# Moving the per-layer embedding product earlier, to replace the TensorE warm-up matmuls around routing

A Trainium2 kernel in Tile, reviewed for correctness before it was run.

## The reference

~~~python
import jax, jax.numpy as jnp
from jax import lax
import numpy as np
D_MODEL = 1024
BATCH = 1
SEQ = 512
DEPTH = 2
GRID_W = 64
NA_HEADS = 8
NA_HEAD_DIM = 64
NA_WIN_ROWS = 8
NA_WIN_COLS = 16
NA_WIDTH = NA_HEADS * NA_HEAD_DIM
MLA_HEADS = 8
MLA_Q_RANK = 384
MLA_KV_RANK = 256
MLA_NOPE_DIM = 64
MLA_ROPE_DIM = 32
MLA_V_DIM = 64
MLA_WIDTH = MLA_HEADS * MLA_V_DIM
ROPE_BASE = 10000.0
Q_BLOCK = 128
N_EXPERTS = 16
EC_CAPACITY = 2
EXPERT_FF = 1024
PLE_DIM = 256
RMS_EPS = 1e-6
IN_SPLITS = [NA_WIDTH, NA_WIDTH, NA_WIDTH, MLA_Q_RANK, MLA_KV_RANK, MLA_ROPE_DIM, D_MODEL, D_MODEL]
IN_COLS = sum(IN_SPLITS)
IN_CUTS = [int(c) for c in np.cumsum(IN_SPLITS)[:-1]]
kernel_name = "hybrid_na_mla_ec_moe_encoder"
def rmsnorm(x, g):
    xf = x.astype(jnp.float32)
    y = xf * lax.rsqrt(jnp.mean(xf * xf, axis=-1, keepdims=True) + RMS_EPS)
    return (y * g.astype(jnp.float32)).astype(x.dtype)
def rope(x, pos):
    dim = x.shape[-1]
    half = dim // 2
    freqs = 1.0 / (ROPE_BASE ** (jnp.arange(0, dim, 2, dtype=jnp.float32) / dim))
    ang = pos.astype(jnp.float32)[:, None] * freqs[None, :]
    shape = (ang.shape[0],) + (1,) * (x.ndim - 3) + (half,)
    cos = jnp.cos(ang).reshape(shape).astype(x.dtype)
    sin = jnp.sin(ang).reshape(shape).astype(x.dtype)
    x1, x2 = x[..., :half], x[..., half:]
    return jnp.concatenate([x1 * cos - x2 * sin, x2 * cos + x1 * sin], axis=-1)
def rope2d(x, rows_pos, cols_pos):
    half = x.shape[-1] // 2
    return jnp.concatenate([rope(x[..., :half], rows_pos), rope(x[..., half:], cols_pos)], axis=-1)
def neighbourhood_attention(q, k, v, rpb):
    B, S, H, d = q.shape
    rows = S // GRID_W
    kh = min(NA_WIN_ROWS, rows)
    kw = NA_WIN_COLS
    scale = d ** -0.5
    qg = q.reshape(B, rows, GRID_W, H, d).transpose(1, 0, 2, 3, 4)
    kg = k.reshape(B, rows, GRID_W, H, d)
    vg = v.reshape(B, rows, GRID_W, H, d)
    col = jnp.arange(GRID_W)
    col_start = jnp.clip(col - kw // 2, 0, GRID_W - kw)
    col_idx = col_start[:, None] + jnp.arange(kw)[None, :]
    col_bias_idx = col_idx - col[:, None] + (NA_WIN_COLS - 1)
    def row_block(args):
        r, q_row = args
        r0 = jnp.clip(r - kh // 2, 0, rows - kh)
        k_rows = lax.dynamic_slice_in_dim(kg, r0, kh, axis=1)
        v_rows = lax.dynamic_slice_in_dim(vg, r0, kh, axis=1)
        k_win = k_rows[:, :, col_idx]
        v_win = v_rows[:, :, col_idx]
        row_bias_idx = r0 + jnp.arange(kh) - r + (NA_WIN_ROWS - 1)
        bias = rpb[:, row_bias_idx][:, :, col_bias_idx]
        bias = bias.transpose(0, 2, 1, 3).astype(jnp.float32)
        s = jnp.einsum('bqhd,bkqjhd->bhqkj', q_row, k_win).astype(jnp.float32) * scale + bias[None]
        pr = jax.nn.softmax(s.reshape(B, H, GRID_W, kh * kw), axis=-1)
        pr = pr.reshape(B, H, GRID_W, kh, kw).astype(v.dtype)
        return jnp.einsum('bhqkj,bkqjhd->bqhd', pr, v_win)
    out = lax.map(row_block, (jnp.arange(rows), qg))
    return out.transpose(1, 0, 2, 3, 4).reshape(B, S, H * d)
def latent_attention(q_lat, kv_lat, k_rope, q_norm, wq_up, kv_norm, wkv_up, rows_pos, cols_pos):
    B, S, _ = q_lat.shape
    H = MLA_HEADS
    q = (rmsnorm(q_lat, q_norm) @ wq_up).reshape(B, S, H, MLA_NOPE_DIM + MLA_ROPE_DIM)
    q_nope, q_pe = q[..., :MLA_NOPE_DIM], q[..., MLA_NOPE_DIM:]
    q_pe = rope2d(q_pe, rows_pos, cols_pos)
    kv = (rmsnorm(kv_lat, kv_norm) @ wkv_up).reshape(B, S, H, MLA_NOPE_DIM + MLA_V_DIM)
    k_nope, v = kv[..., :MLA_NOPE_DIM], kv[..., MLA_NOPE_DIM:]
    k_pe = rope2d(k_rope, rows_pos, cols_pos)
    k = jnp.concatenate([k_nope, jnp.broadcast_to(k_pe[:, :, None, :], (B, S, H, MLA_ROPE_DIM))], axis=-1)
    qf = jnp.concatenate([q_nope, q_pe], axis=-1)
    dqk = MLA_NOPE_DIM + MLA_ROPE_DIM
    scale = dqk ** -0.5
    nb = S // Q_BLOCK
    qb = qf.reshape(B, nb, Q_BLOCK, H, dqk).transpose(1, 0, 2, 3, 4)
    def block(qblk):
        s = jnp.einsum('bqhd,bkhd->bhqk', qblk, k).astype(jnp.float32) * scale
        pr = jax.nn.softmax(s, axis=-1).astype(v.dtype)
        return jnp.einsum('bhqk,bkhv->bqhv', pr, v)
    out = lax.map(block, qb)
    return out.transpose(1, 0, 2, 3, 4).reshape(B, S, H * MLA_V_DIM)
def expert_choice_moe(h, w_router, w1, w3, w2):
    B, S, D = h.shape
    cap = EC_CAPACITY * S // N_EXPERTS
    logits = jnp.einsum('bsd,de->bse', h, w_router).astype(jnp.float32)
    aff = jax.nn.softmax(logits, axis=-1)
    vals, idx = lax.top_k(aff.transpose(0, 2, 1), cap)
    bidx = jnp.arange(B)[:, None, None]
    xg = h[bidx, idx]
    h1 = jnp.einsum('becd,edf->becf', xg, w1)
    h3 = jnp.einsum('becd,edf->becf', xg, w3)
    out = jnp.einsum('becf,efd->becd', jax.nn.silu(h1) * h3, w2)
    out = out * vals.astype(h.dtype)[..., None]
    return jnp.zeros_like(h).at[bidx, idx].add(out)
def setup_inputs(seed: int = 0) -> dict:
    key = jax.random.key(seed)
    ks = jax.random.split(key, 24)
    def nrm(k, shape, scale):
        return jax.random.normal(k, shape, jnp.float32) * scale
    def gain(k, shape):
        return 1.0 + 0.01 * jax.random.normal(k, shape, jnp.float32)
    L, D = DEPTH, D_MODEL
    return {
        "x": nrm(ks[0], (BATCH, SEQ, D), 1.0),
        "p": nrm(ks[1], (DEPTH, BATCH, SEQ, PLE_DIM), 1.0),
        "norm_mix": gain(ks[2], (L, D)),
        "w_in": nrm(ks[3], (L, D, IN_COLS), D ** -0.5),
        "na_rpb": nrm(ks[4], (L, NA_HEADS, 2 * NA_WIN_ROWS - 1, 2 * NA_WIN_COLS - 1), 0.02),
        "mla_q_norm": gain(ks[5], (L, MLA_Q_RANK)),
        "mla_wq_up": nrm(ks[6], (L, MLA_Q_RANK, MLA_HEADS * (MLA_NOPE_DIM + MLA_ROPE_DIM)), MLA_Q_RANK ** -0.5),
        "mla_kv_norm": gain(ks[7], (L, MLA_KV_RANK)),
        "mla_wkv_up": nrm(ks[8], (L, MLA_KV_RANK, MLA_HEADS * (MLA_NOPE_DIM + MLA_V_DIM)), MLA_KV_RANK ** -0.5),
        "w_na_o": nrm(ks[9], (L, NA_WIDTH, D), NA_WIDTH ** -0.5),
        "w_mla_o": nrm(ks[10], (L, MLA_WIDTH, D), MLA_WIDTH ** -0.5),
        "w_out": nrm(ks[11], (L, D, D), D ** -0.5),
        "norm_moe": gain(ks[12], (L, D)),
        "w_router": nrm(ks[13], (L, D, N_EXPERTS), D ** -0.5),
        "moe_w1": nrm(ks[14], (L, N_EXPERTS, D, EXPERT_FF), D ** -0.5),
        "moe_w3": nrm(ks[15], (L, N_EXPERTS, D, EXPERT_FF), D ** -0.5),
        "moe_w2": nrm(ks[16], (L, N_EXPERTS, EXPERT_FF, D), EXPERT_FF ** -0.5),
        "norm_ple": gain(ks[17], (L, D)),
        "ple_gate_w": nrm(ks[18], (L, D, D), D ** -0.5),
        "ple_w": nrm(ks[19], (L, PLE_DIM, D), PLE_DIM ** -0.5),
        "norm_final": gain(ks[20], (D,)),
    }
def reference(x, p, norm_mix, w_in, na_rpb, mla_q_norm, mla_wq_up, mla_kv_norm, mla_wkv_up,
              w_na_o, w_mla_o, w_out, norm_moe, w_router, moe_w1, moe_w3, moe_w2,
              norm_ple, ple_gate_w, ple_w, norm_final):
    B, S, D = x.shape
    t = jnp.arange(S)
    rows_pos = t // GRID_W
    cols_pos = t % GRID_W
    for i in range(DEPTH):
        h = rmsnorm(x, norm_mix[i])
        proj = h @ w_in[i]
        na_q, na_k, na_v, q_lat, kv_lat, k_rope, gate_a, gate_b = jnp.split(proj, IN_CUTS, axis=-1)
        y_a = neighbourhood_attention(na_q.reshape(B, S, NA_HEADS, NA_HEAD_DIM),
                                      na_k.reshape(B, S, NA_HEADS, NA_HEAD_DIM),
                                      na_v.reshape(B, S, NA_HEADS, NA_HEAD_DIM),
                                      na_rpb[i]) @ w_na_o[i]
        y_b = latent_attention(q_lat, kv_lat, k_rope, mla_q_norm[i], mla_wq_up[i],
                               mla_kv_norm[i], mla_wkv_up[i], rows_pos, cols_pos) @ w_mla_o[i]
        merged = jax.nn.sigmoid(gate_a) * y_a + jax.nn.sigmoid(gate_b) * y_b
        x = x + merged @ w_out[i]
        x = x + expert_choice_moe(rmsnorm(x, norm_moe[i]), w_router[i], moe_w1[i], moe_w3[i], moe_w2[i])
        ple_gate = jax.nn.sigmoid(rmsnorm(x, norm_ple[i]) @ ple_gate_w[i])
        x = x + ple_gate * (p[i] @ ple_w[i])
    return rmsnorm(x, norm_final)
_drawn_inputs = setup_inputs
def setup_inputs(seed=0):
    import zlib
    import numpy as np
    out = dict(_drawn_inputs(seed))
    spreads = {}
    factors = {'norm_mix': 8.0,
     'na_rpb': 8.0,
     'mla_q_norm': 8.0,
     'mla_kv_norm': 8.0,
     'norm_moe': 4.176,
     'norm_ple': 185.445,
     'norm_final': 200.0}
    for name, (base, spread) in spreads.items():
        noise = np.random.default_rng([zlib.crc32(name.encode()), seed]).standard_normal(out[name].shape)
        drawn = base * np.exp(spread * noise) if base else spread * noise
        out[name] = __import__('jax').numpy.asarray(drawn.astype(out[name].dtype))
    for name, factor in factors.items():
        out[name] = (out[name] * factor).astype(out[name].dtype)
    return out
~~~

## The kernel before

This version passed the check below.

Parts that the change does not touch are left out, as marked.

~~~python
from contextlib import ExitStack
import ml_dtypes
import numpy as np
import concourse.bass as bass
import concourse.tile as tile
from concourse import mybir
from concourse._compat import with_exitstack
F32 = mybir.dt.float32
F32R = mybir.dt.float32r
I32 = mybir.dt.int32
BF16 = mybir.dt.bfloat16
AF = mybir.ActivationFunctionType
ALU = mybir.AluOpType
AX = mybir.AxisListType
PSUM = bass.MemoryType.PSUM
P = 128
D = 1024
S = 512
NE = 16
CAP = 64
NEARLY = 6
ONE = 4
NA_ = 6
RING = 15
BLOCKED = 4
EARLY_END = ONE * 8 + min(ONE, BLOCKED) * 4 - 4
GATHER_B = 7
PLE_AT = 11
SPL = 3
GTB = 1
S0B = 2
H0 = 4
PT = 3
PP = 3
LAST_POOL = (0, 1, 2, 3, 4, 5, 6, 7)
EF = 3
CHAIN = 18
START = 11
WARM = (16, 8, 3)
HP = True
ON_POOL = (0, 1, 2, 3, 4, 5, 6, 7)
OHB = 3
OVER = (6, 4, 4, 4)
GATED = (3, 6)
GW, GH = 64, 8
EPS = 1e-6
WIN = ((0, 192), (64, 256), (192, 256), (320, 192))
MARGIN = (0, 64, 64, 64)
NCH = (2, 3, 3, 2)
FIRST = (0, 0, 1, 2)
BOFF = (0, 192, 192, 448)
SLOT = {(0, 0): 0, (0, 1): 1, (1, 0): 2, (1, 1): 3, (1, 2): 4, (2, 1): 5, (2, 2): 6, (2, 3): 7, (3, 2): 8, (3, 3): 9}
@with_exitstack
def trunk(ctx, tc, a, out, L=2, dbg=None):
    nc = tc.nc
    ve, sc, gp, pe = nc.vector, nc.scalar, nc.gpsimd, nc.tensor
    dma = nc.sync.dma_start
    const = ctx.enter_context(tc.tile_pool(name="const", bufs=1))
    small = ctx.enter_context(tc.tile_pool(name="small", bufs=6))
    s8 = ctx.enter_context(tc.tile_pool(name="s8", bufs=15))
    psA = ctx.enter_context(tc.tile_pool(name="psA", bufs=3, space=PSUM))
    psS = ctx.enter_context(tc.tile_pool(name="psS", bufs=2, space=PSUM))
    psT = ctx.enter_context(tc.tile_pool(name="psT", bufs=2, space=PSUM))
    psO = ctx.enter_context(tc.tile_pool(name="psO", bufs=1, space=PSUM))
    def slot(dt=F32, shape=(P, 4, S)):
        return s8.tile(list(shape), dt, tag="s8", name="s8")
    x = const.tile([P, 4, D], F32, name="x")
    def load_x(c):
        dma(x[:, c, :], a["x"][c * P:(c + 1) * P, :])
    load_x(0)
    def load(name):
        t = const.tile(list(a[name].shape), F32, name=name)
        dma(t, a[name])
        return t
    ident = load("ident")
    def acopy(o, i, scale=1.0):
        sc.activation(o, i, AF.Copy, scale=scale)
    def bc(ap, n):
        return ap.unsqueeze(2).to_broadcast([P, ap.shape[1], n])
    def rstd_of(ss, n, width, scale=1.0):
        with tc.high_priority() if HP else ExitStack():
            return rstd_of_(ss, n, width, scale)
    def rstd_of_(ss, n, width, scale):
        h = small.tile([P, n], F32, tag="rs_h", name="rs_h")
        f = -0.5 / 1.5 ** 6 / scale ** 2
        ve.tensor_scalar(h, ss, f / width, f * EPS, ALU.mult, ALU.add)
        y = small.tile([P, n], F32, tag="rs_y", name="rs_y")
        t = small.tile([P, n], F32, tag="rs_t", name="rs_t")
        a_ = small.tile([P, n], F32, tag="rs_a", name="rs_a")
        def step(t):
            if n == 1:
                ve.scalar_tensor_tensor(t, y, y, h, ALU.mult, ALU.mult)
            else:
                ve.tensor_tensor(t, y, y, ALU.mult)
                ve.tensor_tensor(t, t, h, ALU.mult)
# ... lines 96 to 99 left out
        step(t)
        ve.scalar_tensor_tensor(y, t, 2 / 3, y, ALU.add, ALU.mult)
        return y
    def warm(n, after):
        if n:
            ps = psA.tile([P, S], F32, tag="A", name="warm")
            with tc.issue_after(after.ins):
                for _ in range(n):
                    pe.matmul(ps[:, 0:P], ident, x[:, 0, 0:P], start=True, stop=True)
    def split(ps, h, lo):
        acopy(h, ps)
        ve.tensor_sub(lo, ps, h.bitcast(F32))
    def mm3(ps, pairs):
        n = 3 * len(pairs)
        i = 0
        for (sh, sl), (mh, ml) in pairs:
            for s_, m_ in ((sh, mh), (sh, ml), (sl, mh)):
                pe.matmul(ps, s_, m_, start=(i == 0), stop=(i == n - 1))
                i += 1
    first = True
    for l in range(L):
        w_in = a["w_in"][l]
        wst = ExitStack()
        wp = wst.enter_context(tc.tile_pool(name=f"w{l}", bufs=3, reuse_waits="tile"))
        def load_w(src, kc, n):
            raw = wp.tile([P, kc, n], F32, tag="raw", bufs=2, name="raw")
            d = dma(raw, src.rearrange("(k p) n -> p k n", p=P))
            wh = wp.tile([P, kc, n], F32R, tag="wh", name="wh")
            wl = wp.tile([P, kc, n], F32R, tag="wl", name="wl")
            acopy(wh, raw)
            ve.tensor_sub(wl, raw, wh.bitcast(F32))
            return wh, wl, d
        hh = [slot(F32R) for _ in range(2)]
        hl = [slot(F32R) for _ in range(2)]
        hT_h = [hh[k // 4][:, k % 4, :] for k in range(8)]
        hT_l = [hl[k // 4][:, k % 4, :] for k in range(8)]
        with tc.tile_pool(name=f"n{l}", bufs=2, side="right", reuse_waits="tile") as np_:
            grow = np_.tile([P, D], F32, bufs=1, name="grow")
            dma(grow, a["g_mix"][l])
            for c in range(4):
                if first and c:
                    load_x(c)
                ss = small.tile([P, 1], F32, tag="ss", name="ss")
                xn = np_.tile([P, D], F32, tag="xn", name="xn")
                sc.activation(xn, x[:, c, :], AF.Square, accum_out=ss)
                r = rstd_of(ss, 1, D)
                ve.scalar_tensor_tensor(xn, x[:, c, :], r, grow, ALU.mult, ALU.mult)
                cs_ = slice(c * P, (c + 1) * P)
                for q in range(2):
                    ps = psT.tile([P, 4, P], F32, tag="T", name="tp")
                    for k in range(4):
                        pe.transpose(ps[:, k, :], xn[:, (4 * q + k) * P:(4 * q + k + 1) * P], ident)
                    split(ps, hh[q][:, :, cs_], hl[q][:, :, cs_])
        if first:
            first = False
            gains, lgains, iota, wr = (load(n) for n in ("gains", "lgains", "iota", "w_router"))
        def w_cols(c0, n):
            return [load_w(w_in[i * 512:(i + 1) * 512, c0:c0 + n], 4, n) for i in range(2)]
        def tok_proj(c0, n, sink):
            w = w_cols(c0, n)
            for cc in range(2):
                ps = psA.tile([P, 2, 256], F32, tag="A", name="tokp")
# ... lines 162 to 166 left out
        def wide(tiles, sh, sl, names):
            ps = [(psA if c < 3 else psS).tile([P, S], F32, tag="A" if c < 3 else "S", name=names) for c in range(4)]
# ... lines 169 to 178 left out
        def t_proj(c0, sink):
            w = w_cols(c0, 256)
            for j in range(2):
                ps = psA.tile([P, S], F32, tag="A", name="tp_")
# ... lines 183 to 186 left out
        vp = vt.enter_context(tc.tile_pool(name=f"ql{l}", bufs=1, side="right", reuse_waits="tile"))
        lt = ExitStack()
        lp = lt.enter_context(tc.tile_pool(name=f"lat{l}", bufs=1, side="right", reuse_waits="tile"))
        lat = lp.tile([P, 4, 704], F32, name="lat")
        tq = lp.tile([P, 2, S], F32, name="tq")
        dma(tq, a["tq"])
        tk = lp.tile([P, 4, 2, 32], F32, name="tk")
# ... lines 194 to 217 left out
        ss = small.tile([P, 8], F32, tag="ss8", name="ss8")
        for c in range(4):
            junk = psS.tile([P, 384], F32, tag="S", name="junk")
            sc.activation(junk, lat[:, c, 0:384], AF.Square, accum_out=ss[:, c:c + 1])
            junk = psS.tile([P, 256], F32, tag="S", name="junk")
# ... lines 223 to 226 left out
        kr = lp.tile([P, 4, 4, 32], F32, name="kr")
        t0 = kr[:, :, 0, :]
        t1 = lp.tile([P, 4, 32], F32, name="t1")
# ... lines 230 to 239 left out
        for k in range(5):
            ps = psT.tile([P, S], F32, tag="T", name="tp")
# ... lines 242 to 246 left out
        krT = psT.tile([P, S], F32, tag="T", name="krT")
# ... lines 248 to 252 left out
        ql = [None] * H0 + [vp.tile([P, S], F32R, name=f"ql{h}") for h in range(H0, 8)]
        for g in range(4):
            w = load_w(a["wq_up"][l][:, g * 256:(g + 1) * 256], 3, 256)
            for j in range(2):
                ps = psA.tile([P, S], F32, tag="A", name="qup")
# ... lines 258 to 268 left out
        kl = [None] * H0 + [vp.tile([P, S], F32R, name=f"kl{h}") for h in range(H0, 4)] + [ks_[:, h, :] for h in range(4)]
# ... lines 270 to 277 left out
        for g in range(2):
            w = load_w(a["wkv_up"][l][:, g * 256:(g + 1) * 256], 2, 256)
            for j in range(2):
                ps = psA.tile([P, S], F32, tag="A", name="kup")
# ... lines 282 to 291 left out
        for g in range(2):
            w = load_w(a["wkv_up"][l][:, 512 + g * 256:512 + (g + 1) * 256], 2, 256)
            for cc in range(2):
                ps = psA.tile([P, 2, 256], F32, tag="A", name="vup")
# ... lines 296 to 305 left out
        with tc.tile_pool(name=f"mla{l}", bufs=2, side="right", reuse_waits="tile") as ap_:
            for pr in range(4):
                for half in range(2):
                    pts = []
                    for hh_ in range(2):
                        h = 2 * pr + hh_
                        pt = ap_.tile([P, 4, 256], F32, tag="pt", bufs=PT, name="pt")
                        for cc in range(2):
                            c = 2 * half + cc
                            s = psS.tile([P, S], F32, tag="S", name="s")
# ... lines 316 to 320 left out
                            nm = small.tile([P, 1], F32, tag="nm", name="nm")
                            ve.tensor_reduce(nm, s, AX.X, ALU.max, negate=True)
                            sm = small.tile([P, 1], F32, tag="sm", name="sm")
                            pr_ = ap_.tile([P, S], F32, tag="p", bufs=PP, name="p")
                            sc.activation(pr_, s, AF.Exp, bias=nm, accum_out=sm)
                            rs = small.tile([P, 1], F32, tag="rs", name="rs")
                            ve.reciprocal(rs, sm)
                            gp.tensor_scalar(pr_, pr_, rs, 1.0, ALU.mult, ALU.mult)
                            tp = psT.tile([P, 4, P], F32, tag="T", name="tp")
# ... lines 330 to 333 left out
                    o = psO.tile([P, 256], F32, tag="O", name="o")
# ... lines 335 to 349 left out
        mp = mt.enter_context(tc.tile_pool(name=f"m{l}", bufs=3, side="right", reuse_waits="tile"))
        with tc.tile_pool(name=f"na{l}", bufs=2, side="right", reuse_waits="tile") as ap_:
            pad = [ap_.tile([P, NCH[c] * P], F32, tag=f"pad{c}", bufs=1, name=f"pad{c}") for c in range(4)]
            for b in pad:
                gp.memset(b, 0.0)
            for pr in range(4):
                pts = []
                for hh_ in range(2):
                    h = 2 * pr + hh_
                    bias = ap_.tile([P, 640], F32, tag="bias", name="bias")
                    sc.dma_start(bias, a["bias"][l, h])
                    pt = ap_.tile([P, 10, P], F32, tag="pt", bufs=3, name="pt")
                    for c in range(4):
                        k0, kn = WIN[c]
                        s = psS.tile([P, 256], F32, tag="S", name="s")
# ... lines 365 to 368 left out
                        sb = ap_.tile([P, 256], F32, tag="sb", bufs=3, name="sb")
                        nm = small.tile([P, 1], F32, tag="nm", name="nm")
                        ve.tensor_tensor_reduce(out=sb[:, :kn], in0=s[:, :kn], in1=bias[:, BOFF[c]:BOFF[c] + kn], scale=-1.0,
                                                scalar=3.0e38, op0=ALU.add, op1=ALU.min, accum_out=nm)
                        sm = small.tile([P, 1], F32, tag="sm", name="sm")
                        sc.activation(sb[:, :kn], sb[:, :kn], AF.Exp, scale=-1.0, bias=nm, accum_out=sm)
                        rs = small.tile([P, 1], F32, tag="rs", name="rs")
# ... lines 376 to 379 left out
                        tp = psT.tile([P, 3, P], F32, tag="T", name="tp")
                        for j in range(n):
                            pe.transpose(tp[:, j, :], pb[:, j * P:(j + 1) * P], ident)
                        i0 = SLOT[(FIRST[c], c)]
                        (acopy if c % 2 else ve.tensor_copy)(pt[:, i0:i0 + 2 * n - 1:2, :], tp[:, :n, :])
                    pts.append(pt)
                o = psO.tile([P, S], F32, tag="O", name="o")
                for i, (j, q0, qn, s0) in enumerate(((0, 0, 2, 0), (3, 2, 2, 8), (1, 0, 3, 2), (2, 1, 3, 5))):
                    for hh_ in range(2):
                        h = 2 * pr + hh_
                        pe.matmul(o[hh_ * 64:(hh_ + 1) * 64, q0 * P:(q0 + qn) * P], v[:, j, h * 64:(h + 1) * 64],
                                  pts[hh_][:, s0:s0 + qn, :].rearrange("p a b -> p (a b)"), start=(i == 0), stop=(i == 3),
                                  skip_group_check=True)
                put_y(o, ya_h[:, pr, :], ya_l[:, pr, :])
        if dbg and l == 0:
            dma(dbg["ya"].rearrange("(k p) t -> p k t", p=P), ya_h.bitcast(F32))
        tb = [slot() for _ in range(2)]
        m_h = [slot(F32R) for _ in range(2)]
        m_l = [slot(F32R) for _ in range(2)]
        for br, (g0, wo, yh, yl) in enumerate(((2240, a["w_mla_o"][l], yb_h, yb_l), (3264, a["w_na_o"][l], ya_h, ya_l))):
            for g in range(4):
                sg = []
                def gate(j, ps):
                    t = mp.tile([P, S], F32, tag="sg", name="sg")
                    sc.activation(t, ps, AF.Tanh, scale=0.5)
                    sg.append(t)
                t_proj(g0 + g * 256, gate)
                w = load_w(wo[:, g * 256:(g + 1) * 256], 4, 256)
                for j in range(2):
                    m = 2 * g + j
                    ps = psA.tile([P, S], F32, tag="A", name="op")
                    mm3(ps, [((w[0][:, k, j * P:(j + 1) * P], w[1][:, k, j * P:(j + 1) * P]),
                              (yh[:, k, :], yl[:, k, :])) for k in range(4)])
                    tbm = tb[m // 4][:, m % 4, :]
                    if br == 0:
                        ve.scalar_tensor_tensor(tbm, sg[j], 1.0, ps, ALU.add, ALU.mult)
                    else:
                        ve.scalar_tensor_tensor(sg[j], sg[j], 1.0, ps, ALU.add, ALU.mult)
                        ve.tensor_tensor(sg[j], sg[j], tbm, ALU.add)
                        mh, ml = m_h[m // 4][:, m % 4, :], m_l[m // 4][:, m % 4, :]
                        acopy(mh, sg[j])
                        ve.tensor_sub(ml, sg[j], mh.bitcast(F32))
        mt.close()
        rt = ExitStack()
        rp = rt.enter_context(tc.tile_pool(name=f"r{l}", bufs=1, side="right", reuse_waits="tile"))
        lg = psO.tile([P, 4, NE], F32, tag="O", name="lg")
        ss = small.tile([P, 4, 2], F32, tag="ss16", name="ss16")
        gates = []
        mT_h, mT_l = [[m_[k // 4][:, k % 4, :] for k in range(8)] for m_ in (m_h, m_l)]
        for g in range(2):
            pss, loads = wide([a["w_out"][l][i * 256:(i + 1) * 256, g * S:(g + 1) * S] for i in range(4)], mT_h, mT_l, "xo")
            gates += [loads[1], loads[3]]
            for c in range(4):
                xv = x[:, c, g * S:(g + 1) * S]
                ve.scalar_tensor_tensor(xv, pss[c], 0.5, xv, ALU.mult, ALU.add)
                junk = rp.tile([P, S], F32, tag="junk", bufs=1, name="junk")
                sc.activation(junk, xv, AF.Square, accum_out=ss[:, c, g:g + 1])
                ps = psT.tile([P, 4, P], F32, tag="T", name="tp")
                for k in range(4):
                    m = pe.transpose(ps[:, k, :], xv[:, k * P:(k + 1) * P], ident)
                if g == 1 and c == 3:
                    warm(WARM[2], m)
                t = rp.tile([P, 4, P], F32, tag="h2", bufs=3, name="h2")
                ve.tensor_tensor(t, ps, bc(gains[:, 1, l, 4 * g:4 * g + 4], P), ALU.mult)
                for k in range(4):
                    m_lg = pe.matmul(lg[:, c, :], t[:, k, :], wr[:, l, 4 * g + k, :], start=(g + c + k == 0),
                              stop=(g == 1 and k == 3), skip_group_check=True)
        rt.close()
        wst.close()
        if dbg and l == 0:
            dma(dbg["x1"].rearrange("(c p) d -> p c d", p=P), x)
        et = ExitStack()
        ep = et.enter_context(tc.tile_pool(name=f"e{l}", bufs=2, reuse_waits="tile"))
        rt = ExitStack()
        rp = rt.enter_context(tc.tile_pool(name=f"g{l}", bufs=1, side="right", reuse_waits="tile"))
        kt = ExitStack()
        kp = kt.enter_context(tc.tile_pool(name=f"k{l}", bufs=1, side="right", reuse_waits="tile"))
        ft = ExitStack()
        fw = ft.enter_context(tc.tile_pool(name=f"f{l}", bufs=NEARLY - EF, reuse_waits="tile"))
        fw2 = ft.enter_context(tc.tile_pool(name=f"ff{l}", bufs=EF, reuse_waits="tile"))
        nw = [0, None]
        def w_tile(src):
            i = nw[0]
            nw[0] += 1
            j = (i - START) % (RING + NEARLY)
            early = j < NEARLY and START <= i < EARLY_END
            if i in (0,) + GATED:
                nw[1] = gates[1 + (i >= GATED[0]) + (i >= GATED[1])]
            t = ((fw2 if j < EF else fw) if early else s8).tile([P, 2, D], F32, tag="w" if early else "s8", name="w")
            with tc.issue_after(nw[1].ins):
                d = dma(t, src.rearrange("(k p) n -> p k n", p=P))
                if START <= i < CHAIN:
                    nw[1] = d
            return t
        before = [kp.tile([P, 2, S], BF16, tag="row", bufs=3, name="before") for _ in range(2)]
        for i in range(2):
            sc.dma_start(before[i], a["before"][:, 2 * i:2 * i + 2, :])
        s4_ = small.tile([P, 4], F32, tag="s4_", name="s4_")
        ve.tensor_reduce(s4_, ss, AX.X, ALU.add)
        rx = rstd_of(s4_, 4, D)
        lgs = ep.tile([P, 4, NE], F32, bufs=1, name="lgs")
        aff = ep.tile([P, 4, NE], F32, bufs=1, name="aff")
        pos = ep.tile([P, 4, NE], F32, bufs=1, name="pos")
        ve.tensor_tensor(lgs, lg, bc(rx, NE), ALU.mult)
        nm = small.tile([P, 4], F32, tag="nm4", name="nm4")
        ve.tensor_reduce(nm, lgs, AX.X, ALU.max, negate=True)
        ve.tensor_tensor(lgs, lgs, bc(nm, NE), ALU.add)
        sc.activation(lgs, lgs, AF.Exp)
        sm = small.tile([P, 4], F32, tag="sm4", name="sm4")
        ve.tensor_reduce(sm, lgs, AX.X, ALU.add)
        ve.reciprocal(sm, sm)
        ve.tensor_tensor(aff, lgs, bc(sm, NE), ALU.mult)
        warm(WARM[1], m_lg)
        rowp = []
        for _ in range(2):
            rowp.append(psT.tile([P, S], F32, tag="T", name="rowp"))
            for c in range(4):
                m = pe.matmul(rowp[-1][:, c * P:(c + 1) * P], aff[:, c, 0:1].to_broadcast([P, P]), ident, start=(c == 0), stop=(c == 3), skip_group_check=True)
        warm(WARM[0], m)
        na = small.tile([P, 4], F32, tag="nm4", name="na")
        ve.tensor_scalar(na, aff[:, :, 0], -2.0 ** 60, None, ALU.mult)
        junk, junk2 = (psS.tile([P, S], F32, tag="S", name="junk") for _ in range(2))
        rank = small.tile([P, 2, 4], F32, tag="ss16", name="rank")
# ... lines 503 to 505 left out
        pos0 = ep.tile([P, 4], F32, bufs=1, name="pos0")
# ... lines 507 to 509 left out
        def gather_one(e):
            s0 = rp.tile([P, 4, CAP], F32, tag="s0", bufs=S0B, name="s0")
            for c in range(4):
                at = pos[:, c, e:e + 1] if e else pos0[:, c:c + 1]
                ve.tensor_scalar(s0[:, c, :], iota, at, rx[:, c:c + 1], ALU.is_equal, ALU.mult)
            xt = rp.tile([P, S], F32, tag="xt", name="xt")
            xg = rp.tile([P, 4, 2, CAP], F32, tag="xg0", bufs=2, name="xg0")
            g2 = g_moe.rearrange("p (h j) -> p j h", h=2)
            n = 1 if e else 2
            w = S // n
            for i in range(n):
                ps = psS.tile([P, w], F32, tag="S", name="gat")
                for c in range(4):
                    for hf in range(2):
                        pe.matmul(ps[hf * 64:(hf + 1) * 64, :], s0[:, c, :], x[:, c, hf * S + i * w:hf * S + (i + 1) * w],
                                  start=(c == 0), stop=(c == 3))
                xv = xt[:, i * w:(i + 1) * w]
                acopy(xv[:, 0:256], ps[:, 0:256])
                if w > 256:
                    ve.tensor_copy(xv[:, 256:], ps[:, 256:])
                m = w // P
                ps = psT.tile([P, m, 2, CAP], F32, tag="T", name="tp")
                for j in range(m):
                    pe.transpose(ps[:, j].rearrange("p a b -> p (a b)"), xv[:, j * P:(j + 1) * P], ident)
                ve.tensor_tensor(xg[:, m * i:m * i + m], ps, g2[:, m * i:m * i + m].unsqueeze(3).to_broadcast([P, m, 2, CAP]), ALU.mult)
            return lambda k: xg[:, k % 4, k // 4, :]
        xg = gather_one(0)
        aT = psT.tile([P, S], F32, tag="T", name="aT")
        for c in range(4):
            pe.transpose(aT[:NE, c * P:(c + 1) * P], aff[:, c, :], ident)
        def row():
            return kp.tile([NE, S], F32, tag="row", bufs=3, name="row")
        cur = row()
        ve.tensor_copy(cur.rearrange("e (r c) -> e r c", r=GH), aT[:NE, :].rearrange("e (c r) -> e r c", r=GH))
        for _ in range(CAP // 8):
            m8 = kp.tile([NE, 8], F32, tag="m8", bufs=2, name="m8")
# ... lines 546 to 556 left out
        pT = psT.tile([P, 4, NE], F32, tag="T", name="pT")
# ... lines 558 to 565 left out
        def where(pr):
            sv = qp.tile([P, 4, 2, CAP], F32, tag="oh", bufs=OHB, name="sv")
            for c in range(4):
                ve.tensor_tensor(sv[:, c], bc(pos[:, c, 2 * pr:2 * pr + 2], CAP), iota.unsqueeze(1).to_broadcast([P, 2, CAP]), ALU.is_equal)
            ps = psT.tile([P, S], F32, tag="T", name="tp")
            for c in range(4):
                pe.transpose(ps[:, c * P:(c + 1) * P], sv[:, c].rearrange("p a b -> p (a b)"), ident)
            svT = qp.tile([P, S], F32R, tag="svT", bufs=(NE - BLOCKED) // 2, name="svT")
            acopy(svT, ps)
            ps = psT.tile([P, 2], F32, tag="T", name="val")
            for c in range(4):
                pe.matmul(ps, sv[:, c].rearrange("p a b -> p (a b)"), aff[:, c, 2 * pr:2 * pr + 2], start=(c == 0), stop=(c == 3))
            val = qp.tile([P, 1], F32, tag="val", bufs=(NE - BLOCKED) // 2, name="val")
            for ee in range(2):
                r = slice(ee * CAP, (ee + 1) * CAP)
                ve.tensor_scalar(val[r, :], ps[r, ee:ee + 1], 0.5, None, ALU.mult)
            return svT, val
        def gather(pool, e0, n):
            xg = pool.tile([P, 8, n * CAP], F32, tag="xg", bufs=1, name="xg")
            s = ga.tile([P, 4, n, CAP], F32R, tag="sel", bufs=1, name="sel")
            for c in range(4):
                ve.tensor_tensor(s[:, c], bc(pos[:, c, e0:e0 + n], CAP), iota.unsqueeze(1).to_broadcast([P, n, CAP]), ALU.is_equal)
            for k in range(8):
                xh = ga.tile([P, 4, P], F32R, tag="xh", name="xh")
                xl = ga.tile([P, 4, P], F32R, tag="xl", name="xl")
# ... lines 591 to 594 left out
                ps = psS.tile([P, n * CAP], F32, tag="S", name="gat")
                for i in range(8):
                    pe.matmul(ps, (xh if i % 2 == 0 else xl)[:, i // 2, :], s[:, i // 2].rearrange("p a b -> p (a b)"),
                              start=(i == 0), stop=(i == 7))
                if k % 2:
                    sc.activation(xg[:, k, :], ps, AF.Identity, scale=g_moe[:, k:k + 1])
                else:
                    ve.tensor_scalar(xg[:, k, :], ps, g_moe[:, k:k + 1], None, ALU.mult)
            return xg
        def hidden(e, xg, new=None):
            t13 = []
            for wsrc in (a["moe_w1"], a["moe_w3"]):
                ps = psA.tile([P, S], F32, tag="A", name="t13")
                for k in range(8):
                    if k % 2 == 0:
                        w = w_tile(wsrc[l, e][k * P:(k + 2) * P, :])
                    for hf in range(2):
                        products.append(pe.matmul(ps[hf * 64:(hf + 1) * 64, :], xg(k), w[:, k % 2, hf * S:(hf + 1) * S],
                                                  start=(k == 0), stop=(k == 7)))
                t13.append(ps)
            u = ep.tile([P, S], F32, tag="u", bufs=1, name="u")
            sc.activation(u, t13[0], AF.Tanh, scale=0.5)
            ve.scalar_tensor_tensor(u, u, 1.0, t13[0], ALU.add, ALU.mult)
            ve.tensor_tensor(u, u, t13[1], ALU.mult)
            tp = psT.tile([P, 4, 2, CAP], F32, tag="T", name="gT")
            for q in range(4):
                pe.transpose(tp[:, q].rearrange("p a b -> p (a b)"), u[:, q * P:(q + 1) * P], ident)
            gT = new() if new else ep.tile([P, 4, 2, CAP], F32, tag="gT", bufs=GTB, name="gT")
            acopy(gT, tp)
            return gT
        def down(e, gT, ob):
            po = psA.tile([P, S], F32, tag="A", name="po")
            for k in range(8):
                if k % 2 == 0:
                    w = w_tile(a["moe_w2"][l, e][k * P:(k + 2) * P, :])
                for hf in range(2):
                    pe.matmul(po[hf * 64:(hf + 1) * 64, :], gT[:, k % 4, k // 4, :], w[:, k % 2, hf * S:(hf + 1) * S],
                              start=(k == 0), stop=(k == 7))
            r = slice(e % 2 * 64, e % 2 * 64 + 64)
            acopy(ob[r, 0:S], po[0:64, :])
            ve.tensor_copy(ob[r, S:D], po[64:128, :])
        def scatter(pr, ob):
            svT, val = where(pr)
            for hf in range(2):
                oh = qp.tile([P, S], F32R, tag="oh", bufs=OHB, name="oh")
                ol = qp.tile([P, S], F32R, tag="oh", bufs=OHB, name="ol")
                o = ob[:, hf * S:(hf + 1) * S]
                sc.activation(oh, o, AF.Identity, scale=val)
                ve.scalar_tensor_tensor(ol, o, val, oh.bitcast(F32), ALU.mult, ALU.subtract)
                for c in range(4):
                    ps = psS.tile([P, S], F32, tag="S", name="sca")
                    pe.matmul(ps, svT[:, c * P:(c + 1) * P], oh, start=True, stop=False)
                    pe.matmul(ps, svT[:, c * P:(c + 1) * P], ol, start=False, stop=True)
                    xv = x[:, c, hf * S:(hf + 1) * S]
                    ve.tensor_tensor(xv, ps, xv, ALU.add)
        obs, products = [], []
        def outputs():
            t = s8.tile([P, 2, D], F32, tag="s8", name="ob")
            obs.extend((t[:, 0, :], t[:, 1, :]))
        room = []
        def kept():
            if not room:
                t = slot(F32, (P, 4, 4, 2, CAP))
                room.extend(t[:, i] for i in range(4))
            return room.pop(0)
        gTs, pw = [], []
        for e in range(ONE):
            gT = hidden(e, xg)
            if e % 4 == 0 and e < BLOCKED:
                outputs()
            if e < ONE - 1:
                with tc.issue_after(products[-1].ins):
                    xg = gather_one(e + 1)
            else:
                ft.close()
                qt = ExitStack()
                qp = qt.enter_context(tc.tile_pool(name=f"q{l}", bufs=2, reuse_waits="tile"))
                gt = ExitStack()
                ga = gt.enter_context(tc.tile_pool(name=f"ga{l}", bufs=2, reuse_waits="tile"))
            if e < BLOCKED:
                down(e, gT, obs[e // 2])
            else:
                gTs.append(gT)
        xgA = gather(ga, ONE, NA_)
        rt.close()
        st, xt_, pt_ = ExitStack(), ExitStack(), ExitStack()
        def load_s(src, k=4):
            raw, h = slot(), slot(F32R)
            lo = slot(F32R) if k == 4 else h[:, k:2 * k, :]
            dma(raw[:, 0:k, :], src.rearrange("(k p) n -> p k n", p=P))
            for i in range(0, k, 2):
                acopy(h[:, i:i + 2, :], raw[:, i:i + 2, :])
                ve.tensor_sub(lo[:, i:i + 2, :], raw[:, i:i + 2, :], h[:, i:i + 2, :].bitcast(F32))
            return h, lo
        for e in range(ONE, NE):
            if e % 4 == 0 and e < BLOCKED:
                outputs()
            if e == GATHER_B:
                xgB = gather(xt_.enter_context(tc.tile_pool(name=f"x{l}", bufs=1, side="right", reuse_waits="tile")), ONE + NA_, NE - ONE - NA_)
            if e == ONE + NA_:
                gt.close()
                pp = pt_.enter_context(tc.tile_pool(name=f"ple{l}", bufs=2, reuse_waits="tile"))
            i = (e - ONE) % NA_
            xg = xgA if e < ONE + NA_ else xgB
            gT = hidden(e, lambda k: xg[:, k, i * CAP:(i + 1) * CAP], kept if e >= BLOCKED else None)
            if e < BLOCKED:
                down(e, gT, obs[e // 2])
            else:
                gTs.append(gT)
            if e == GATHER_B:
                for pr in range(min(e + 1, BLOCKED) // 2):
                    scatter(pr, obs[pr])
            if e % 2 and GATHER_B < e < BLOCKED:
                scatter(e // 2, obs[e // 2])
            if e == PLE_AT:
                pT_ = load_s(a["p"][l], 2)
                for hf in range(2):
                    w = load_s(a["ple_w"][l][:, hf * S:(hf + 1) * S], 2)
                    pw.append(pp.tile([P, 4, S], F32, tag="pw", name="pw"))
                    for c in range(4):
                        ps = psO.tile([P, S], F32, tag="O", name="pw")
                        cs_ = slice(c * P, (c + 1) * P)
                        mm3(ps, [((pT_[0][:, k, cs_], pT_[1][:, k, cs_]), (w[0][:, k, :], w[1][:, k, :])) for k in range(2)])
                        acopy(pw[hf][:, c, :], ps, 0.5)
        xt_.close()
        hp_ = st.enter_context(tc.tile_pool(name=f"hp{l}", bufs=16, side="right", reuse_waits="tile"))
        pairs = range(BLOCKED // 2, NE // 2)
        wheres = [where(pr) for pr in pairs]
        ss = small.tile([P, 4, 4], F32, tag="ss16", name="ss16")
        G = [slot() for _ in range(2)]
        def load_wg(q):
            raw, h, lo = slot(F32, (P, 2, D)), slot(F32R, (P, 2, D)), slot(F32R, (P, 2, D))
            dma(raw, a["ple_gate_w"][l][q * 256:(q + 1) * 256, :].rearrange("(k p) n -> p k n", p=P))
            for k in range(2):
                g = gains[:, 2, l, 2 * q + k:2 * q + k + 1]
                sc.activation(h[:, k, :], raw[:, k, :], AF.Identity, scale=g)
                ve.scalar_tensor_tensor(lo[:, k, :], raw[:, k, :], g, h[:, k, :].bitcast(F32), ALU.mult, ALU.subtract)
            return h, lo
        def product(hps, w, c, hf):
            ps = psA.tile([P, S], F32, tag="A", name="pg")
            hp, cols = hps[c], slice(hf * S, (hf + 1) * S)
            mm3(ps, [((hp[0][:, k, :], hp[1][:, k, :]), (w[0][:, k, cols], w[1][:, k, cols])) for k in range(2)])
            return ps
        todo = []
        for q in range(4):
            cols = slice(q * 256, (q + 1) * 256)
            parts = []
            for n, pr in enumerate(pairs):
                if n == len(pairs) - 2:
                    wg = load_wg(q)
                po = psA.tile([P, 256], F32, tag="A", name="po")
                ws = []
                for ee in range(2):
                    w = slot(F32, (P, 8, 256))
                    dma(w, a["moe_w2"][l, 2 * pr + ee][:, cols].rearrange("(k p) n -> p k n", p=P))
                    ws.append(w)
                for k in range(8):
                    for ee in range(2):
                        pe.matmul(po[ee * CAP:(ee + 1) * CAP, :], gTs[2 * n + ee][:, k % 4, k // 4, :], ws[ee][:, k, :],
                                  start=(k == 0), stop=(k == 7))
                for _ in range(-(-len(todo) // max(OVER[q] - n, 1))):
                    todo.pop(0)()
                o = qp.tile([P, 2, 256], F32R, tag="oh", bufs=OHB, name="oh")
# ... lines 758 to 763 left out
                for c in range(0, 4, 2):
                    ps = psS.tile([P, 2, 256], F32, tag="S", name="sca")
# ... lines 766 to 770 left out
            for c in range(4):
                junk = pp.tile([P, S], F32, tag="spl", bufs=SPL, name="junk")
                sc.activation(junk[:, 0:256], x[:, c, cols], AF.Square, accum_out=ss[:, c, q:q + 1])
            if q == 3:
                s4_ = small.tile([P, 4], F32, tag="s4_", name="s4_")
# ... lines 776 to 778 left out
            for c in range(4):
                ps = psT.tile([P, 2, P], F32, tag="T", name="tp")
                for k in range(2):
                    pe.transpose(ps[:, k, :], x[:, c, (2 * q + k) * P:(2 * q + k + 1) * P], ident)
                hp = [hp_.tile([P, 2, P], F32R, tag="hp", name="hp") for _ in range(2)]
                split(ps, *hp)
                hps.append(hp)
            def partial(c, hf, q=q, hps=hps, wg=wg):
                ps, g = product(hps, wg, c, hf), G[hf][:, c, :]
                if q == 0:
# ... lines 789 to 797 left out
        for c in range(4):
# ... lines 799 to 806 left out
            if last:
                ss1 = small.tile([P, 1], F32, tag="ss", name="ss")
# ... lines 809 to 822 left out
def _constants():
# ... lines 824 to 841 left out
    return {
        "before": np.ascontiguousarray(before.reshape(4, P, S).transpose(1, 0, 2)),
        "ident": np.eye(P, dtype=f),
        "tq": np.ascontiguousarray(tq),
        "tk": np.ascontiguousarray(tk),
        "iota": np.tile(np.arange(1, CAP + 1, dtype=f), (P, 1)),
    }
def _swap(w):
    s = w.shape
    return w.reshape(s[:-1] + (2, 2, 8))[..., ::-1, :].reshape(s)
def _bias_index():
    idx = np.full((P, 640), 15 * 31, np.int64)
    cq, r = np.arange(P) // GH, np.arange(P) % GH
    for c in (0, 1, 3):
# ... lines 856 to 862 left out
        idx[:, BOFF[c]:BOFF[c] + kn] = np.where(inside, flat, 15 * 31)
    return idx
def _layout(inputs):
    i = {k: np.asarray(v) for k, v in inputs.items()}
    L = i["w_in"].shape[0]
# ... lines 868 to 888 left out
    o["w_router"] = np.ascontiguousarray(i["w_router"].reshape(L, 8, P, NE).transpose(2, 0, 1, 3))
    for k in ("w_na_o", "w_mla_o", "w_out", "moe_w1", "moe_w3", "moe_w2", "ple_gate_w", "ple_w"):
        o[k] = np.ascontiguousarray(i[k])
    return o
def kernel(**inputs):
    import concourse.bacc as bacc
    from concourse.bass_utils import run_bass_kernel_spmd
    arrays = _layout(inputs)
    nc = bacc.Bacc("TRN2", target_bir_lowering=False, num_devices=1)
    aps, maps = {}, {}
    for name, v in arrays.items():
        aps[name] = nc.dram_tensor(f"in_{name}_dram", v.shape, mybir.dt.from_np(v.dtype), kind="ExternalInput").ap()
        maps[f"in_{name}_dram"] = v
    out = nc.dram_tensor("out_0_dram", (S, D), F32, kind="ExternalOutput").ap()
    with tile.TileContext(nc, schedule_with_timeline_sim=True) as tc:
        trunk(tc, aps, out)
    r = run_bass_kernel_spmd(nc, [maps], core_ids=[0])
    y = np.asarray(r.results[0]["out_0_dram"])
    return np.ascontiguousarray(np.swapaxes(y.reshape(GW, GH, D), 0, 1).reshape(1, S, D))
~~~

## The change

The product `p @ ple_w` does not depend on the residual stream, so it can be computed at any time in the layer. The change loads its operands during the output projection and issues its 48 matmuls from a generator. Four `fill` calls place those matmuls in the gaps around routing, where dummy `warm` matmuls used to keep the PE clock up, so the filler becomes useful work. The results stay in two `s8` slots until the gate stage. The pool grows to 16 slots, paid for by a smaller DMA scratch and by dropping the old `pw` tiles.

~~~diff
--- before.py
+++ after.py
@@ -20,13 +20,12 @@
 CAP = 64
 NEARLY = 6
 ONE = 4
 NA_ = 6
-RING = 15
+RING = 14
 BLOCKED = 4
 EARLY_END = ONE * 8 + min(ONE, BLOCKED) * 4 - 4
 GATHER_B = 7
-PLE_AT = 11
 SPL = 3
 GTB = 1
 S0B = 2
 H0 = 4
@@ -35,9 +34,9 @@
 LAST_POOL = (0, 1, 2, 3, 4, 5, 6, 7)
 EF = 3
 CHAIN = 18
 START = 11
-WARM = (16, 8, 3)
+FILL = (4, 8, 18, 18)
 HP = True
 ON_POOL = (0, 1, 2, 3, 4, 5, 6, 7)
 OHB = 3
 OVER = (6, 4, 4, 4)
@@ -56,9 +55,9 @@
     ve, sc, gp, pe = nc.vector, nc.scalar, nc.gpsimd, nc.tensor
     dma = nc.sync.dma_start
     const = ctx.enter_context(tc.tile_pool(name="const", bufs=1))
     small = ctx.enter_context(tc.tile_pool(name="small", bufs=6))
-    s8 = ctx.enter_context(tc.tile_pool(name="s8", bufs=15))
+    s8 = ctx.enter_context(tc.tile_pool(name="s8", bufs=16))
     psA = ctx.enter_context(tc.tile_pool(name="psA", bufs=3, space=PSUM))
     psS = ctx.enter_context(tc.tile_pool(name="psS", bufs=2, space=PSUM))
     psT = ctx.enter_context(tc.tile_pool(name="psT", bufs=2, space=PSUM))
     psO = ctx.enter_context(tc.tile_pool(name="psO", bufs=1, space=PSUM))
@@ -99,14 +98,8 @@
         ve.scalar_tensor_tensor(y, a_, 1.25, y, ALU.add, ALU.mult)
         step(t)
         ve.scalar_tensor_tensor(y, t, 2 / 3, y, ALU.add, ALU.mult)
         return y
-    def warm(n, after):
-        if n:
-            ps = psA.tile([P, S], F32, tag="A", name="warm")
-            with tc.issue_after(after.ins):
-                for _ in range(n):
-                    pe.matmul(ps[:, 0:P], ident, x[:, 0, 0:P], start=True, stop=True)
     def split(ps, h, lo):
         acopy(h, ps)
         ve.tensor_sub(lo, ps, h.bitcast(F32))
     def mm3(ps, pairs):
@@ -419,17 +412,44 @@
                         mh, ml = m_h[m // 4][:, m % 4, :], m_l[m // 4][:, m % 4, :]
                         acopy(mh, sg[j])
                         ve.tensor_sub(ml, sg[j], mh.bitcast(F32))
         mt.close()
+        def load_s(src, k=4):
+            raw, h = slot(), slot(F32R)
+            lo = slot(F32R) if k == 4 else h[:, k:2 * k, :]
+            dma(raw[:, 0:k, :], src.rearrange("(k p) n -> p k n", p=P))
+            for i in range(0, k, 2):
+                acopy(h[:, i:i + 2, :], raw[:, i:i + 2, :])
+                ve.tensor_sub(lo[:, i:i + 2, :], raw[:, i:i + 2, :], h[:, i:i + 2, :].bitcast(F32))
+            return h, lo
         rt = ExitStack()
         rp = rt.enter_context(tc.tile_pool(name=f"r{l}", bufs=1, side="right", reuse_waits="tile"))
         lg = psO.tile([P, 4, NE], F32, tag="O", name="lg")
+        def embedding():
+            for hf in range(2):
+                for c in range(4):
+                    ps = psA.tile([P, S], F32, tag="A", name="pw")
+                    cs_ = slice(c * P, (c + 1) * P)
+                    n = 0
+                    for k in range(2):
+                        for i, j in ((0, 0), (0, 1), (1, 0)):
+                            yield pe.matmul(ps, pT_[i][:, k, cs_], pws[hf][j][:, k, :], start=(n == 0), stop=(n == 5))
+                            n += 1
+                    acopy(pw[hf][:, c, :], ps, 0.5)
+        def fill(n, after):
+            with tc.issue_after(after.ins):
+                for _, m in zip(range(n), embed):
+                    pass
         ss = small.tile([P, 4, 2], F32, tag="ss16", name="ss16")
         gates = []
         mT_h, mT_l = [[m_[k // 4][:, k % 4, :] for k in range(8)] for m_ in (m_h, m_l)]
         for g in range(2):
             pss, loads = wide([a["w_out"][l][i * 256:(i + 1) * 256, g * S:(g + 1) * S] for i in range(4)], mT_h, mT_l, "xo")
             gates += [loads[1], loads[3]]
+            if g == 0:
+                pT_ = load_s(a["p"][l], 2)
+                pws = [load_s(a["ple_w"][l][:, hf * S:(hf + 1) * S], 2) for hf in range(2)]
+                pw = [slot() for _ in range(2)]
             for c in range(4):
                 xv = x[:, c, g * S:(g + 1) * S]
                 ve.scalar_tensor_tensor(xv, pss[c], 0.5, xv, ALU.mult, ALU.add)
                 junk = rp.tile([P, S], F32, tag="junk", bufs=1, name="junk")
@@ -437,9 +457,10 @@
                 ps = psT.tile([P, 4, P], F32, tag="T", name="tp")
                 for k in range(4):
                     m = pe.transpose(ps[:, k, :], xv[:, k * P:(k + 1) * P], ident)
                 if g == 1 and c == 3:
-                    warm(WARM[2], m)
+                    embed = embedding()
+                    fill(FILL[0], m)
                 t = rp.tile([P, 4, P], F32, tag="h2", bufs=3, name="h2")
                 ve.tensor_tensor(t, ps, bc(gains[:, 1, l, 4 * g:4 * g + 4], P), ALU.mult)
                 for k in range(4):
                     m_lg = pe.matmul(lg[:, c, :], t[:, k, :], wr[:, l, 4 * g + k, :], start=(g + c + k == 0),
@@ -488,15 +509,15 @@
         sm = small.tile([P, 4], F32, tag="sm4", name="sm4")
         ve.tensor_reduce(sm, lgs, AX.X, ALU.add)
         ve.reciprocal(sm, sm)
         ve.tensor_tensor(aff, lgs, bc(sm, NE), ALU.mult)
-        warm(WARM[1], m_lg)
+        fill(FILL[1], m_lg)
         rowp = []
         for _ in range(2):
             rowp.append(psT.tile([P, S], F32, tag="T", name="rowp"))
             for c in range(4):
                 m = pe.matmul(rowp[-1][:, c * P:(c + 1) * P], aff[:, c, 0:1].to_broadcast([P, P]), ident, start=(c == 0), stop=(c == 3), skip_group_check=True)
-        warm(WARM[0], m)
+        fill(FILL[2], m)
         na = small.tile([P, 4], F32, tag="nm4", name="na")
         ve.tensor_scalar(na, aff[:, :, 0], -2.0 ** 60, None, ALU.mult)
         junk, junk2 = (psS.tile([P, S], F32, tag="S", name="junk") for _ in range(2))
         rank = small.tile([P, 2, 4], F32, tag="ss16", name="rank")
@@ -615,8 +636,10 @@
             u = ep.tile([P, S], F32, tag="u", bufs=1, name="u")
             sc.activation(u, t13[0], AF.Tanh, scale=0.5)
             ve.scalar_tensor_tensor(u, u, 1.0, t13[0], ALU.add, ALU.mult)
             ve.tensor_tensor(u, u, t13[1], ALU.mult)
+            if e == 0:
+                fill(FILL[3], products[-1])
             tp = psT.tile([P, 4, 2, CAP], F32, tag="T", name="gT")
             for q in range(4):
                 pe.transpose(tp[:, q].rearrange("p a b -> p (a b)"), u[:, q * P:(q + 1) * P], ident)
             gT = new() if new else ep.tile([P, 4, 2, CAP], F32, tag="gT", bufs=GTB, name="gT")
@@ -656,9 +679,9 @@
             if not room:
                 t = slot(F32, (P, 4, 4, 2, CAP))
                 room.extend(t[:, i] for i in range(4))
             return room.pop(0)
-        gTs, pw = [], []
+        gTs = []
         for e in range(ONE):
             gT = hidden(e, xg)
             if e % 4 == 0 and e < BLOCKED:
                 outputs()
@@ -677,16 +700,8 @@
                 gTs.append(gT)
         xgA = gather(ga, ONE, NA_)
         rt.close()
         st, xt_, pt_ = ExitStack(), ExitStack(), ExitStack()
-        def load_s(src, k=4):
-            raw, h = slot(), slot(F32R)
-            lo = slot(F32R) if k == 4 else h[:, k:2 * k, :]
-            dma(raw[:, 0:k, :], src.rearrange("(k p) n -> p k n", p=P))
-            for i in range(0, k, 2):
-                acopy(h[:, i:i + 2, :], raw[:, i:i + 2, :])
-                ve.tensor_sub(lo[:, i:i + 2, :], raw[:, i:i + 2, :], h[:, i:i + 2, :].bitcast(F32))
-            return h, lo
         for e in range(ONE, NE):
             if e % 4 == 0 and e < BLOCKED:
                 outputs()
             if e == GATHER_B:
@@ -705,18 +720,8 @@
                 for pr in range(min(e + 1, BLOCKED) // 2):
                     scatter(pr, obs[pr])
             if e % 2 and GATHER_B < e < BLOCKED:
                 scatter(e // 2, obs[e // 2])
-            if e == PLE_AT:
-                pT_ = load_s(a["p"][l], 2)
-                for hf in range(2):
-                    w = load_s(a["ple_w"][l][:, hf * S:(hf + 1) * S], 2)
-                    pw.append(pp.tile([P, 4, S], F32, tag="pw", name="pw"))
-                    for c in range(4):
-                        ps = psO.tile([P, S], F32, tag="O", name="pw")
-                        cs_ = slice(c * P, (c + 1) * P)
-                        mm3(ps, [((pT_[0][:, k, cs_], pT_[1][:, k, cs_]), (w[0][:, k, :], w[1][:, k, :])) for k in range(2)])
-                        acopy(pw[hf][:, c, :], ps, 0.5)
         xt_.close()
         hp_ = st.enter_context(tc.tile_pool(name=f"hp{l}", bufs=16, side="right", reuse_waits="tile"))
         pairs = range(BLOCKED // 2, NE // 2)
         wheres = [where(pr) for pr in pairs]
@@ -893,9 +898,9 @@
 def kernel(**inputs):
     import concourse.bacc as bacc
     from concourse.bass_utils import run_bass_kernel_spmd
     arrays = _layout(inputs)
-    nc = bacc.Bacc("TRN2", target_bir_lowering=False, num_devices=1)
+    nc = bacc.Bacc("TRN2", target_bir_lowering=False, num_devices=1, dynamic_dma_scratch_size=2048)
     aps, maps = {}, {}
     for name, v in arrays.items():
         aps[name] = nc.dram_tensor(f"in_{name}_dram", v.shape, mybir.dt.from_np(v.dtype), kind="ExternalInput").ap()
         maps[f"in_{name}_dram"] = v
~~~

## The check

The check is the build for the chip, then a run in the instruction-level simulator with its race detector on. The run must end, and the outputs must be finite and agree with the reference within bounds. The ways it can end:

A. it passes
B. a data race: two accesses to the same memory (SBUF, PSUM or DRAM) that nothing orders, a PSUM bank conflict among them
C. a semaphore race: a wait that different increments can meet, or an increment or clear that is not ordered with a wait and can change what the wait sees
D. deadlock or hang: instructions wait on each other for ever, whether the build finds the cycle, the simulator stops, or the run times out
E. NaN or inf turns up in an output or on the way
F. wrong values: finite, but they differ from the reference by more than the check allows
G. a read of memory that was never written or still holds another tile's data, or an access out of bounds
H. the build refuses the kernel: no space, an operand or instruction that the hardware rules do not allow, or a check of the builder such as low-precision accumulation
I. the chip stops the program with an error

## The review, before the run

**Generator against its consumers.** This is the riskiest new code, so it is counted exactly. `embedding()` yields 2 (hf) × 4 (c) × 2 (k) × 3 = 48 matmuls. After each group of six, `acopy(pw[hf][:, c, :], ps, 0.5)` stands behind the last `yield`, so it runs only when the generator is resumed once more.

`fill` advances it with `zip(range(n), embed)`. The range comes first, so each call takes exactly n items and never touches `embed` again.
- `FILL[0]` = 4: group 0 is partly done.
- `FILL[1]` = 8, total 12: copy 0 is emitted and group 1's matmuls are complete.
- `FILL[2]` = 18, total 30: copies 1 to 3 are emitted, and group 4 (hf=1, c=0) is multiplied but not yet copied.
- `FILL[3]` = 18, total 48: copies 4, 5 and 6 are emitted, and group 7's six matmuls are issued.

The generator is then suspended at its 48th yield. Nothing resumes it, because the diff holds no drain. In layer 1, `embed = embedding()` rebinds the name. Dropping a suspended generator closes it at the yield and does not run the statement after it.

The copy for hf=1, c=3 is therefore never emitted, in either layer. `pw[1][:, 3, :]` has no writer, and the last PSUM tile has no reader. The old code copied all eight blocks in a plain loop.

The later gate stage multiplies by `pw[hf][:, c, :]` for every token chunk and half. Those lines are left out, but the output needs all eight blocks. `pw[1]` owns a slot through its writes at c=0..2, so Tile can schedule the read at c=3 with no producer to wait for. The slot is one of 16 that rotated through `hh`, `m_h`, raw loads and weights, so its last 2 KiB still belong to an earlier tile. The simulator refuses such a read. If those bytes had never been written, they would be NaN.

**s8 slots: safe.**
- At the output projection, `m_h` and `m_l` hold four slots. The three `load_s` calls plus `pw` need at most eight, and raws free early.
- In hidden(0), three operand slots, `pw[0]` and eight weight tiles make 12 before `pw[1]` is written.
- At the tail, gTs take 3, `pw` 2, `G` 2, two generations of gate weights plus one raw 5, and `ws` 2. That is 14 of 16.
- `RING = 14` only steers which pool a weight uses.

**psA, three banks: safe.** In hidden(0), group 4 plus the two `t13` tiles fill all three. Group 4's copy comes at the start of `FILL[3]` and depends only on matmuls already issued, so group 5 gets a bank.

**Order: safe.** `issue_after` edges point to earlier PE instructions (`m`, `m_lg`, `products[-1]`), so no cycle forms. Groups left open across fills sit in their own bank, so `start=(n == 0)` clears no other group's bits.

**Space: likely safe.** `s8` grows by 8 KiB per partition. The Trainium skill's SBUF page puts the default descriptor scratch at 16 KiB. Cutting it to 2 KiB returns more than 8 KiB, if that option sets the same carveout. The visible DMAs use sync and scalar, which need no descriptor ring in SBUF. The `ple` pool also loses its 16 KiB of `pw`.

**Numerics and layout: safe.** The three split products and the 0.5 scale match the removed `mm3` code. `load_s` is moved unchanged, and `lo` in `h[:, 2:4]` is fully written for k=2.

**Least trust:** `zip(range(n), embed)` with FILL summing to exactly 48, and the copy behind the last yield.

Chances: A 4%, B 2%, C 1%, D 3%, E 5%, F 3%, G 79%, H 3%, I 0%.

Forecast: G

## The result

The version read memory that it had not written, or went out of bounds.

~~~text
RuntimeError: Attempt to read data for sbuf tensor s8_3575 (id: 563) accessed memory that's potentially conflicting with
  - s8_2601 (line 65, id: 451)
~~~

## The repair

A later version passed the same check. Against the failing version:

~~~diff
--- before.py
+++ after.py
@@ -633,18 +633,19 @@
                         products.append(pe.matmul(ps[hf * 64:(hf + 1) * 64, :], xg(k), w[:, k % 2, hf * S:(hf + 1) * S],
                                                   start=(k == 0), stop=(k == 7)))
                 t13.append(ps)
             u = ep.tile([P, S], F32, tag="u", bufs=1, name="u")
             sc.activation(u, t13[0], AF.Tanh, scale=0.5)
             ve.scalar_tensor_tensor(u, u, 1.0, t13[0], ALU.add, ALU.mult)
             ve.tensor_tensor(u, u, t13[1], ALU.mult)
             if e == 0:
                 fill(FILL[3], products[-1])
+                assert not list(embed)
             tp = psT.tile([P, 4, 2, CAP], F32, tag="T", name="gT")
             for q in range(4):
                 pe.transpose(tp[:, q].rearrange("p a b -> p (a b)"), u[:, q * P:(q + 1) * P], ident)
             gT = new() if new else ep.tile([P, 4, 2, CAP], F32, tag="gT", bufs=GTB, name="gT")
             acopy(gT, tp)
             return gT
         def down(e, gT, ob):
             po = psA.tile([P, S], F32, tag="A", name="po")
             for k in range(8):
~~~

## Why

**The lines.** Inside `embedding()`, each group of six matmuls is followed by its evacuation:

`acopy(pw[hf][:, c, :], ps, 0.5)`

The six `yield pe.matmul(...)` come before it. A generator stops at each `yield`, so this copy is issued only if the generator is advanced again after the sixth matmul of the group.

The generator is advanced only by `fill`, through `for _, m in zip(range(n), embed)`. With the range first, `zip` finds the range exhausted after n items and does not touch `embed` again.

**The arithmetic.** There are 2 × 4 × 2 × 3 = 48 yields. `FILL = (4, 8, 18, 18)` sums to 48, so the running totals are 4, 12, 30 and 48.

- After 12, copy 0 has been issued and group 1 has only its matmuls.
- After 30, copies 0 to 3 have been issued.
- After 48, copies 0 to 6 have been issued. Group 7, which is hf=1 and c=3, has all its matmuls and no copy.

Nothing advances `embed` a 49th time. In the next layer the name is bound to a new generator. The same count holds in both layers.

**How the message arises.** `pw = [slot() for _ in range(2)]` takes two tiles from the shared `s8` pool. `pw[1]` gets a slot at its first write, c=0, and is written for c=0, 1 and 2. Its quarter c=3 is never written, so those bytes still belong to the slot's previous owner. A later read of that quarter has no producer to wait for, and the simulator refuses it.

The message fits. From the hunk that starts at line 55 of the new file, line 65 is `return s8.tile(list(shape), dt, tag="s8", name="s8")`, the body of `slot`. The other tile is also named `s8`, the name `slot` gives, whereas weight tiles from `w_tile` are named `w`.

**The repair.** It is one line, directly after the last fill:

`assert not list(embed)`

`list(embed)` resumes the generator past its 48th yield. The last `acopy` is issued, the loops end and the list is empty. The assertion also checks that no matmul was left over, so a `FILL` with too small a sum stops the build.

This is a cure, since it adds the missing write of real data. Nothing else differs between the failing version and the one that passed. So the 16-slot pool, `RING = 14`, the smaller DMA scratch, the move of `load_s` and the `issue_after` edges were not the cause.

The copy is a side effect inside an `assert`. Under Python's `-O` the statement would be dropped and the fault would return (not run). Draining on its own line and asserting on the result would avoid that (not run).

**What is not settled.** The gate-stage lines that read `pw` are left out, so the reading instruction is inferred. The tile numbers do not say which layer the run had reached, nor which earlier buffer `s8_2601` was.

## On a chip

It would do harm. Going by the code, nothing writes `pw[1][:, 3, :]`, so a chip, with no owner check shown to stop it, would use whatever the slot's previous tile left there as the embedding term for 128 tokens and 512 columns in each layer. That rests on the code, with the reading lines inferred because they are left out.

## The review in hindsight

The review was right on both the cause and the letter. The deciding step was to set the generator's yield count, 48, against the running totals of `FILL` and to ask what lies after the last yield: "The generator is then suspended at its 48th yield. Nothing resumes it, because the diff holds no drain."

Two details made that firm. It noted that in `zip(range(n), embed)` the range is asked first, so no call advances the generator one extra step. It also noted that dropping a suspended generator does not run the statement after the yield.

It then followed the missing copy to a tile whose other quarters are written. Such a tile holds a slot, so the read can be scheduled. That is why it chose a read of another tile's bytes over a deadlock or NaN. The slot, bank, ordering and space points it called safe or likely safe agree with the passing version, which changed none of them.

## What to carry to other kernels

When a loop becomes a generator that is fed in instalments, look at the statements after the last `yield`: they run only if something asks once more than there are items. Add up the instalments, compare them with the yield count, and check the argument order of `zip`. Make sure there is an explicit drain, preferably not inside an `assert`. A tile that is only partly written still takes a slot, so in the simulator the missing part can appear at a distant consumer as a read of another tile's bytes.
